# A change to a kernel

A Trainium2 kernel in raw Bass. Each change is traced through the code before it is run; then its result is given, and at the end why.

## The inputs

From the reference program:

~~~python
D_MODEL = 1024
BATCH = 1
SEQ = 512
DEPTH = 1
HG_HEADS = 4
HG_HEAD_K = 128
HG_HEAD_V = 128
HG_KEY = HG_HEADS * HG_HEAD_K
HG_VAL = HG_HEADS * HG_HEAD_V
GLA_HEADS = 4
GLA_HEAD_K = 64
GLA_HEAD_V = 128
GLA_KEY = GLA_HEADS * GLA_HEAD_K
GLA_VAL = GLA_HEADS * GLA_HEAD_V
GLA_GATE_RANK = 16
GLA_GATE_NORMALIZER = 16.0
MIX_WIDTH = HG_VAL + GLA_VAL
IN_SPLITS = (HG_KEY, HG_KEY, HG_VAL, HG_VAL, GLA_KEY, GLA_KEY, GLA_VAL, GLA_GATE_RANK, GLA_VAL)
IN_WIDTH = sum(IN_SPLITS)
CHUNK = 64
PEER_HEADS = 8
PEER_N_KEYS = 128
PEER_N_EXPERTS = PEER_N_KEYS * PEER_N_KEYS
PEER_QUERY_DIM = 256
PEER_HALF = PEER_QUERY_DIM // 2
PEER_TOPK = 16
PEER_BLOCK = 128
EPS = 1e-6
D_MIX = D_MODEL
HEAD_DIM = 64
RET_WIDTH = D_MIX // 2
SB_WIDTH = D_MIX - RET_WIDTH
N_RET_HEADS = RET_WIDTH // HEAD_DIM
N_SB_HEADS = SB_WIDTH // HEAD_DIM
RET_CHUNK = 128
SB_BLOCK = 128
ROPE_BASE = 10000.0
IN_COLS = 4 * RET_WIDTH + 3 * SB_WIDTH
N_KEYS = 128
N_EXPERTS = N_KEYS * N_KEYS
def setup_inputs(seed=0):
    out = dict(first_inputs(seed))
    for name, value in second_inputs(seed + 1).items():
        if name != "x":
            out[name + "_2"] = value
    return out
def setup_inputs(seed=0):
    import zlib
    import numpy as np
    out = dict(_drawn_inputs(seed))
    spreads = {}
    factors = {'hg_lower_logits': 3.486,
     'hg_norm_g': 2.736,
     'sb_q_gain_2': 2.977,
     'sb_k_gain_2': 3.081,
     'gla_norm_g': 3.164,
     'norm2_g': 2.691}
    for name, (base, spread) in spreads.items():
        noise = np.random.default_rng([zlib.crc32(name.encode()), seed]).standard_normal(out[name].shape)
        drawn = base * np.exp(spread * noise) if base else spread * noise
        out[name] = __import__('jax').numpy.asarray(drawn.astype(out[name].dtype))
    for name, factor in factors.items():
        out[name] = (out[name] * factor).astype(out[name].dtype)
    return out
~~~

## The kernel

This version passes the check below. Parts that the changes do not touch are left out, as marked.

~~~python
from contextlib import ExitStack
import numpy as np
import concourse.bass as bass
from concourse import mybir
F32 = mybir.dt.float32
U32 = mybir.dt.uint32
I32 = mybir.dt.int32
ALU = mybir.AluOpType
ACT = mybir.ActivationFunctionType
AX_X = mybir.AxisListType.X
P = 128
D = 1024
KC = D // P
SEQ = 512
NT = SEQ // P
SEC = 512
CHUNK = 64
NCH = SEQ // CHUNK
# ... lines 19 to 25 stand in the diff
NEG = -3.0e38
TWO_PI = 6.283185307179586
ROUND = 12582912.0
def constants():
# ... lines 30 to 36 left out
    return {
        "c_ident": np.eye(P, dtype=np.float32),
        "c_levels": np.stack(levels, 1).astype(np.float32).reshape(P, NLEV * P),
        "c_reset": np.broadcast_to((np.arange(SEQ) % CHUNK != 0).astype(np.float32), (P, SEQ)).copy(),
        "c_sticks": np.stack([-(j >= i).astype(np.float32), -np.ones((P, P), np.float32),
# ... lines 42 to 47 stand in the diff
    def __init__(self, eng, sem):
        self.eng, self.sem, self.n = eng, sem, 0
    def restart(self):
        self.eng.sem_clear(self.sem)
        self.n = 0
    def __call__(self, ins):
        self.n += 1
        ins.then_inc(self.sem, 1)
        self.eng.wait_ge(self.sem, self.n)
class Seen:
    def __init__(self, eng):
        self.eng, self.n = eng, {}
    def next(self, sem, by=1):
        self.n[sem.name] = self.n.get(sem.name, 0) + by
        self.eng.wait_ge(sem, self.n[sem.name])
def build(nc, a, out, mod_dram, two_pi):
    with ExitStack() as ctx:
        def sb(name, cols, dt=F32):
            return ctx.enter_context(nc.sbuf_tensor(name, [P, cols], dt))[:, :]
        def sem(name):
            return ctx.enter_context(nc.semaphore(name))
        psum = ctx.enter_context(nc.psum_tensor("psum", [P, 8 * 512], F32))[:, :]
        ps = [psum[:, n * 512:(n + 1) * 512] for n in range(8)]
        x = sb("x", NT * D).rearrange("p (t d) -> p t d", t=NT)
        hn = sb("hn", NT * D).rearrange("p (t d) -> p t d", t=NT)
        hT_ = sb("hT", NT * D)
        hT = hT_.rearrange("p (k n) -> p k n", k=KC)
        w_ = sb("w", 2 * KC * SEC)
        wsec = [w_[:, s * KC * SEC:(s + 1) * KC * SEC].rearrange("p (k n) -> p k n", k=KC) for s in range(2)]
        big = sb("big", 64 * 256)
        modm = sb("mod", 6 * D)
        mod = modm.rearrange("p (r d) -> p r d", r=6)
        rows = sb("rows", 3 * D).rearrange("p (r d) -> p r d", r=3)
        tmp = sb("tmp", 12 * 256)
        srow = sb("srow", 1024)
        lev_ = sb("levels", NLEV * P)
        ident = sb("ident", P)
        small = sb("small", 256)
        def part(base, at_kib, kib, dt=F32):
            v = base[:, int(at_kib * 256):int((at_kib + kib) * 256)]
            return v if dt == F32 else v.bitcast(dt)
# ... lines 89 to 102 left out
        tot = part(small, 0, 0.1875)
        offs = part(rows[:, 2, :], 2, 0.5625).rearrange("p (l g c) -> p l g c", l=3, g=6)
        levels = lev_
# ... lines 106 to 112 stand in the diff
        tv = part(modm, 2, 0.125).rearrange("p (s k) -> p s k", s=2)
        ti = part(modm, 2.125, 0.125, U32)
# ... lines 115 to 123 stand in the diff
        paf = part(tmp, 1.5, 0.5)
        ia = part(tmp, 2, 0.5)
        ib = part(tmp, 2.5, 0.5)
        idf = part(tmp, 3, 0.5)
        idx = part(tmp, 4, 2, U32)
        gate = part(tmp, 6, 2)
# ... lines 130 to 147 left out
        freq = small[:, 208:240]
        iota = small[:, 240:256]
        ss = small[:, 0:32]
        var = small[:, 32:64]
# ... lines 152 to 170 stand in the diff
        row_in = sem("rows_landed")
# ... lines 172 to 184 left out
        x_ready = sem("x_ready")
# ... lines 186 to 200 left out
        top_ready = sem("experts_chosen")
        u_in = [sem(f"u_landed{b}") for b in range(RING)]
        v_in = [sem(f"v_landed{b}") for b in range(RING)]
        u_free, v_free = sem("u_slots_free"), sem("v_slots_free")
        act_in, act_out, c8_ready = sem("gelu_wanted"), sem("gelu_ready"), sem("weights_of_group_ready")
# ... lines 206 to 212 left out
        sp_ready = sem("stays_ready")
# ... lines 214 to 219 stand in the diff
            return [(w, s * SEC) for s in range(k)]
# ... lines 221 to 223 left out
        order += cols(a["ada_w_2"], 12) + cols(a["w_out"], 2) + cols(a["peer_w_q"], 4)
        order += cols(a["w_in_2"], 7) + cols(a["w_out_2"], 2) + cols(a["peer_w_query_2"], 4)
        outputs = [0 if ADA <= n < ADA + 12 else 4 for n in range(len(order))]
# ... lines 227 to 232 stand in the diff
        def _(sp):
            def load_section(n):
                w, at = order[n]
                if n >= 2:
                    if ADA <= n - 2 < ADA + 12:
                        sp.wait_ge(ada_done, n - 1 - ADA)
# ... lines 239 to 244 stand in the diff
            sp.dma_start(ident, a["c_ident"]).then_inc(cst_in, 16)
# ... lines 246 to 251 stand in the diff
            with nc.allow_non_contiguous_dma(reason="a few hundred values, one to a partition"):
                sp.dma_start(lb3[:, 0:2, :], a["hg_lower_logits"].rearrange("r (h p) -> p r h", p=P)).then_inc(cst_in, 16)
                sp.dma_start(bg, a["gla_b_gate"].rearrange("(h p) -> p h", p=P)).then_inc(cst_in, 16)
                sp.dma_start(ccol[:, 0:KC], a["c_2"].rearrange("(k p) -> p k", p=P)).then_inc(cst_in, 16)
                sp.dma_start(pos, a["positions_2"].rearrange("(t p) -> p t", p=P)).then_inc(cst_in, 16)
            sp.dma_start(srow[:, 0:128], a["hg_norm_g"].partition_broadcast(P)).then_inc(cst_in, 16)
            sp.dma_start(srow[:, 128:256], a["gla_norm_g"].partition_broadcast(P)).then_inc(cst_in, 16)
# ... lines 259 to 272 left out
            sp.dma_start(keysT, layer_keys[0].rearrange("d (m n) -> d m n", m=16)).then_inc(keys_in, 16)
# ... lines 274 to 282 stand in the diff
            sp.dma_start(srow[:, 0:512], a["ret_norm_gain_2"].partition_broadcast(P)).then_inc(row_in, 16)
            sp.dma_start(srow[:, 512:576], a["sb_q_gain_2"].partition_broadcast(P)).then_inc(row_in, 16)
# ... lines 285 to 297 stand in the diff
            sp.wait_ge(pv_used, 8 + 16)
# ... lines 299 to 304 stand in the diff
            sp.wait_ge(out_done, 16 * NT)
        @block.tensor
        def _(pe):
            seen = Seen(pe)
# ... lines 309 to 320 left out
            def project_tokens():
                w = section()
                for t in range(NT):
                    bank = next_bank()
                    for k in range(KC):
                        last = nc.tensor.matmul(bank, hT[:, k, t * P:(t + 1) * P], w[:, k, :], start=k == 0, stop=k == KC - 1)
                    last.then_inc(pj_done, 1)
            def project_columns():
                w = section()
                for c in range(SEC // P):
                    bank = next_bank()
                    for k in range(KC):
                        last = nc.tensor.matmul(bank, w[:, k, c * P:(c + 1) * P], hT[:, k, :], start=k == 0, stop=k == KC - 1)
                    last.then_inc(pj_done, 1)
            def transpose4(blocks):
# ... lines 336 to 339 left out
                for b, s in enumerate(blocks):
                    last = nc.tensor.transpose(ps[2 + n % 2][:, b * P:(b + 1) * P], s, ident)
# ... lines 342 to 351 left out
            def queries(layer):
                pe.wait_ge(keys_in, 16 * (2 + layer))
                def scores_of(m):
# ... lines 355 to 357 left out
                    if m >= 2:
                        pe.wait_ge(sc_used, 16 * layer + m - 1)
                    for t in range(NT):
                        last = nc.tensor.matmul(ps[4 + m % 2][:, t * P:(t + 1) * P], qst[m % 2][:, t * P:(t + 1) * P],
                                                keysT[:, m, :], start=True, stop=True)
                    last.then_inc(sc_done, 1)
                for s in range(4):
                    w = section()
                    for c in range(4):
                        bank = next_bank()
                        for k in range(KC):
                            last = nc.tensor.matmul(bank, w[:, k, c * P:(c + 1) * P], hT[:, k, :],
                                                    start=k == 0, stop=k == KC - 1)
                        last.then_inc(pj_done, 1)
# ... lines 372 to 378 stand in the diff
            project_tokens()
            project_tokens()
            project_columns()
            for k in range(KC):
                last = nc.tensor.matmul(ps[4][0:16, :], w_low[:, k, :], hT[:, k, :], start=k == 0, stop=k == KC - 1)
            last.then_inc(low_done, 1)
            project_tokens()
            seen.next(low_copied)
            for c in range(2):
                last = nc.tensor.matmul(ps[5 + c], w_up[:, c * P:(c + 1) * P], glow, start=True, stop=True)
            last.then_inc(low_done, 1)
            project_tokens()
            def mix1(g, h, prt):
# ... lines 392 to 399 left out
                for t in range(NT):
# ... lines 401 to 404 left out
                    for l in range(NLEV):
                        lhs, rhs = (qk[2 + l], qk[2 + l]) if l < NLEV - 1 else (kT[:, g, :], qT[:, g, :])
                        last = nc.tensor.matmul(ps[4 + 2 * (n % 2) + l // 4][:, (l % 4) * P:(l % 4 + 1) * P],
                                                lhs[prt][:, tt], rhs[prt][:, tt], start=True, stop=True)
                    last.then_inc(lev_done, 1)
            def values(h, st, v_of, width, first=False):
                if not first:
                    seen.next(pv_used)
                for t in range(NT):
                    for j in range(t + 1):
                        last = nc.tensor.matmul(ps[0][:, t * width:(t + 1) * width], st[:, j, t * P:(t + 1) * P], v_of(j),
# ... lines 416 to 422 left out
            def modulation(n):
# ... lines 424 to 429 left out
                nc.tensor.matmul(ps[1][0:1, :], ones[0:1, 0:1], ada_b, start=False, stop=True).then_inc(ada_done, 1)
# ... lines 431 to 443 left out
            seen.next(pv_used)
            transpose_tokens()
            project_tokens()
            project_tokens()
            transpose_tokens()
            queries(0)
            transpose_tokens()
            def project_and_turn():
                w = section()
                for t in range(NT):
                    bank = next_bank()
                    for k in range(KC):
                        last = nc.tensor.matmul(bank, hT[:, k, t * P:(t + 1) * P], w[:, k, :], start=k == 0, stop=k == KC - 1)
                    last.then_inc(pj_done, 1)
# ... lines 458 to 493 left out
            for n in range(8 * NT + 1):
                h, j = n // NT, NT - 1 - n % NT
                if n < 8 * NT:
                    if n >= 2:
                        pe.wait_ge(z_used, n - 1)
                    score(h, j, ps[4 + n % 2], True, True).then_inc(z_done, 1)
                if n >= 1:
# ... lines 501 to 507 left out
                    for i in range(NT - 1, j - 1, -1):
                        last = nc.tensor.matmul(bank[:, (i - j) * P:SEQ - j * P], sticks[:, 0 if i == j else 1, :],
                                                stay[h % 2][:, i, i * P:SEQ], start=False, stop=i == j)
                    last.then_inc(ar_done, 1)
# ... lines 512 to 514 left out
            seen.next(pv_used)
            transpose_tokens()
            project_tokens()
# ... lines 518 to 526 stand in the diff
                n_out[0] += 1
                act.wait_ge(pj_done, n + 1)
                return ps[n % 2], pj_free[n % 2]
            def skip(k):
                n_out[0] += k
            def turned(dst):
# ... lines 533 to 535 left out
                nc.scalar.activation(dst, ps[2 + n % 2].rearrange("p (c n) -> p c n", c=4), ACT.Copy).then_inc(tr_free[n % 2], 1)
# ... lines 537 to 540 left out
            def root(n):
                seen.next(var_ready)
                nc.scalar.activation(std[:, 0:n], var[:, 0:n], ACT.Sqrt).then_inc(std_ready, 1)
            def squares(t):
                nc.scalar.activation(hn[:, t, :], x[:, t, :], ACT.Square, accum_out=ss[:, t:t + 1]).then_inc(ss_done, 1)
            def head_out(h, width, at, done):
                act.wait_ge(pv_done, done)
                nc.scalar.activation(hn[:, :, at + h * width:at + (h + 1) * width],
                                     ps[0][:, 0:NT * width].rearrange("p (t n) -> p t n", t=NT), ACT.Copy).then_inc(pv_used, 1)
            for t in range(NT):
# ... lines 551 to 557 stand in the diff
            turn_tokens()
            for c in range(4):
# ... lines 560 to 564 left out
            for t in range(NT):
                bank, free = projected()
                nc.scalar.activation(v1[:, 0, t, :], bank, ACT.Copy).then_inc(free, 1)
# ... lines 568 to 573 left out
            for c in range(4):
                bank, free = projected()
                dst = qT[:, 4 + c, :] if c < 2 else kT[:, 2 + c, :]
                nc.scalar.activation(dst, bank, ACT.Copy, scale=64 ** -0.5 if c < 2 else 1.0).then_inc(free, 1)
# ... lines 578 to 633 left out
            def queries(layer):
                for m in range(16):
                    bank, free = projected()
                    if m >= 2:
                        act.wait_ge(sc_done, 16 * layer + m - 1)
                    nc.scalar.activation(qst[m % 2], bank, ACT.Copy).then_inc(free, 1)
            def gate_exp(t):
                seen.next(dve_to_act)
# ... lines 642 to 660 stand in the diff
            nc.scalar.activation(sin, ang, ACT.Sin).then_inc(act_to_dve, 1)
            nc.scalar.activation(cos, ang, ACT.Sin, scale=0.5).then_inc(act_to_dve, 1)
            for t in range(NT):
                squares(t)
# ... lines 665 to 670 left out
            for t in range(NT):
                bank, free = projected()
                nc.scalar.activation(rv[:, t, :], bank, ACT.Copy).then_inc(free, 1)
# ... lines 674 to 690 left out
            for n in range(8 * NT + 1):
                h, j = n // NT, NT - 1 - n % NT
                if n < 8 * NT:
# ... lines 694 to 700 left out
                    nc.scalar.activation(l, l, ACT.Ln, bias=1.0).then_inc(ln_ready, 1)
                if n >= 1:
# ... lines 703 to 707 left out
                    nc.scalar.activation(st1[h % 2][:, j, j * P:SEQ], ps[6 + m % 2][:, 0:SEQ - j * P], ACT.Exp).then_inc(w_exp, 1)
# ... lines 709 to 714 left out
            queries(1)
# ... lines 716 to 722 stand in the diff
                while len(v.shape) < len(shape):
# ... lines 724 to 732 left out
            def rstd(n, count):
                ts(var[:, 0:n], ss[:, 0:n], 1.0 / count, EPS, ALU.mult, ALU.add).then_inc(var_ready, 1)
# ... lines 735 to 741 left out
            def normed(gain, shift=None):
                seen.next(ss_done, NT)
                rstd(NT, D)
                for t in range(NT):
                    last = stt(hn[:, t, :], x[:, t, :], rs[:, t:t + 1], gain, ALU.mult, ALU.mult)
                    if shift is not None:
                        step(last)
                        last = tt(hn[:, t, :], hn[:, t, :], shift, ALU.add)
                    last.then_inc(src_ready, 1)
            step(nc.vector.memset(ones, 1.0))
# ... lines 752 to 758 stand in the diff
            seen.next(act_to_dve)
            step(tt(lb3[:, 4, :], lb3[:, 4, :], lb3[:, 3, :], ALU.add))
# ... lines 761 to 764 left out
            for c in range(4):
# ... lines 766 to 768 left out
                ts(kT[:, c, :], cum[:, c, :], -1.0, 1.0, ALU.mult, ALU.add).then_inc(dve_to_act, 1)
# ... lines 770 to 772 left out
            for c in range(2):
                dve.wait_ge(low_done, 2)
                ts(cum[:, 4 + c, :], ps[5 + c], bg[:, c:c + 1], None, ALU.add).then_inc(dve_to_act, 1)
# ... lines 776 to 854 left out
            for t in range(NT):
# ... lines 856 to 860 left out
                for m in range(2):
# ... lines 862 to 864 left out
                    last = tt(half, half, sg1[:, m, t, :], ALU.mult)
                last.then_inc(src_ready, 1)
            skip(24)
            assert n_out[0] == before[7], (n_out, before[7])
            for s in range(2):
                for t in range(NT):
                    bank, free, _ = projected()
                    xs = x[:, t, s * SEC:(s + 1) * SEC]
                    tt(xs, xs, bank, ALU.add).then_inc(free, 1)
            normed(rows[:, 1, :])
            def peer(layer):
                skip(16)
                for m in range(16):
                    dve.wait_ge(sc_done, 16 * layer + m + 1)
# ... lines 879 to 902 stand in the diff
                step(nc.vector.match_replace(src, values[:, 0:8], src, NEG))
# ... lines 904 to 910 stand in the diff
                        tv[:, 1, :].unsqueeze(1).to_broadcast([P, TOPK, TOPK]), ALU.add))
                top16(step, cand, hb, hp)
                step(nc.vector.tensor_copy(tif[:, bass.ds(h * (2 * TOPK), 2 * TOPK)], ti))
                step(nc.vector.tensor_copy(bp[:, bass.ds(h * TOPK, TOPK)], hp))
                step(ts(bv[:, bass.ds(h * TOPK, TOPK)], hb, hb[:, 0:1], None, ALU.subtract))
            def numbers_and_gates(t):
                oh3 = onehot.rearrange("p (s k) -> p s k", k=TOPK)
                oh4 = onehot.rearrange("p (h s k) -> p h s k", h=NH, k=TOPK)
                ti4 = tif.rearrange("p (h s k) -> p h s k", h=NH, s=2)
                it = iota.unsqueeze(1).to_broadcast([P, SLOTS, TOPK])
                gt = gate[:, t * SLOTS:(t + 1) * SLOTS]
                gt3 = gt.rearrange("p (h k) -> p h k", k=TOPK)
                nc.vector.tensor_copy(gt, bv).then_inc(dve_to_act, 1)
                for m, dst in ((0, ia), (1, ib)):
                    if m == 0:
                        step(ts(pai, bp, 4, None, ALU.logical_shift_right))
                    else:
                        step(ts(pai, bp, 15, None, ALU.bitwise_and))
                    step(nc.vector.tensor_copy(paf, pai))
                    step(tt(oh3, spread(paf, [P, SLOTS, TOPK]), it, ALU.is_equal))
                    step(tt(oh4, oh4, ti4[:, :, m, :].unsqueeze(2).to_broadcast([P, NH, TOPK, TOPK]), ALU.mult))
                    step(nc.vector.tensor_reduce(dst, oh3, AX_X, ALU.add))
                step(stt(idf, ia, float(NKEY), ib, ALU.mult, ALU.add))
                step(nc.vector.tensor_copy(idx[:, t * SLOTS:(t + 1) * SLOTS], idf))
                seen.next(act_to_dve)
# ... lines 936 to 960 stand in the diff
                    seen.next(ss_done)
                    if t:
                        step(nc.vector.tensor_copy(ss[:, 0:1], ss[:, t:t + 1]))
# ... lines 964 to 971 stand in the diff
            peer(0)
# ... lines 973 to 979 left out
            ts(ang, ang, 3.1415925, -3.1415925, ALU.min, ALU.max).then_inc(dve_to_act, 1)
# ... lines 981 to 1068 left out
            for s in range(2):
                for t in range(NT):
# ... lines 1071 to 1073 left out
                    tt(x[:, t, cs], x[:, t, cs], t3, ALU.add).then_inc(free, 1)
                    dve.wait_ge(free, count)
            normed(rows[:, 1, :], mod[:, 3, :])
            peer(1)
# ... lines 1078 to 1086 stand in the diff
                            slot_free = [pool.to_reg(i * (2 * RING) + ((base + j) * RING + b + 1)) for b in range(RING)]
                            nc.gpsimd.tensor_copy(i8[j], idx[:, bass.ds(i * (2 * RING) + (t * SLOTS + j * RING), RING)])\
                                .then_inc(c_pool, 1)
                            copied = pool.to_reg(i * 2 + (base + j + 1))
                            pool.wait_ge(top_ready, chosen)
                            pool.wait_ge(c_pool, copied)
                            for table, ring, free, landed in ((layer_u, ur, u_free, u_in), (layer_v, vr, v_free, v_in)):
                                for b in range(RING):
                                    pool.wait_ge(top_ready, chosen)
# ... lines 1096 to 1103 left out
def kernel(**inputs):
# ... lines 1105 to 1107 left out
    data = {}
    for name in _INPUTS:
        v = np.ascontiguousarray(inputs[name])
        if name != "norm_f_g" and name != "hg_lower_logits" and v.shape[0] == 1:
            v = v[0]
# ... lines 1113 to 1118 stand in the diff
    out = nc.dram_tensor("out_y", (SEQ, D), F32, kind="ExternalOutput").ap()
    mod_dram = nc.dram_tensor("modulation", (1, 6 * D), F32, kind="Internal").ap()
# ... lines 1121 to 1123 left out
~~~

## The check

Each version is built for the chip and then run in the instruction-level simulator with its race detector on. The run must end, and the outputs must be finite and agree with the reference within bounds. A version can fail by a data race, a semaphore race, a deadlock, NaN or inf, wrong values, a read of memory that it has not written, or a refusal by the build. The simulator fills memory that was never written with NaN and refuses most reads of bytes that still belong to an earlier tile.

## Change 1, to the kernel above

~~~diff
--- before.py
+++ after.py
@@ -19,7 +19,18 @@
 EPS = 1e-6
 NH, TOPK, NKEY = 8, 16, 128
 SLOTS = NH * TOPK
-RING = 8
+RING = 4
+GATHERED = (0, 1)
+DENSE = (2, 3)
+ND = len(DENSE) * P
+QUARTERS = 4
+QA = NKEY // QUARTERS
+BODIES = 8
+BLOCKS = QA // BODIES
+BATCH = 4
+BATCHES = ND // BATCH // BODIES
+STEP_GROUPS = len(GATHERED) * (NH * TOPK // RING) // (QUARTERS * BODIES)
+AHEAD = 4
 GROUPS = SLOTS // RING
 IN_TILE = (64, 32, 16, 8, 4, 2, 1)
 NLEV = len(IN_TILE) + 1
@@ -42,6 +53,7 @@
                               (j < i).astype(np.float32)], 1).reshape(P, 3 * P),
         "c_decay": decay.astype(np.float32),
         "c_freq": np.broadcast_to((10000.0 ** (-np.arange(32) / 32)).astype(np.float32), (P, 32)).copy(),
+        "c_keys": np.broadcast_to(np.arange(P, dtype=np.float32), (P, P)).copy(),
         "c_iota": np.broadcast_to(np.arange(16, dtype=np.float32), (P, 16)).copy(),
     }, (split, rest, float(np.float32(TWO_PI - split - rest)))
 class Chain:
@@ -106,7 +118,6 @@
         s_all = part(big, 0, 32)
         keysT = part(big, 32, 8).rearrange("p (m n) -> p m n", m=16)
         qst = [part(big, 40 + 2 * b, 2) for b in range(2)]
-        s_kept = part(w_, 0, 32)
         onehot = part(modm, 8, 8)
         stage = part(modm, 0, 1).rearrange("p (s n) -> p s n", s=2)
         cand = part(modm, 1, 1)
@@ -115,9 +126,17 @@
         hb = part(modm, 2.25, 0.0625)
         hp = part(modm, 2.3125, 0.0625, U32)
         tif = part(modm, 3, 1)
-        ur = [part(big, 4 * b, 4) for b in range(RING)]
-        vr = [part(big, 32 + 4 * b, 4) for b in range(RING)]
-        y = part(tmp, 8, 4)
+        ur = [part(w_, 4 * b, 4) for b in range(RING)]
+        vr = [part(w_, 16 + 4 * b, 4) for b in range(RING)]
+        gates = [part(big, 32 - 32 * b, 32) for b in range(2)]
+        ub = [part(modm, 4 * b, 4).rearrange("p (k n) -> p k n", k=KC) for b in range(2)]
+        vb = [part(modm, 8 + 4 * b, 4) for b in range(2)]
+        zero_row = modm[0:1, 4096:4608]
+        iaT, nibT, gT = [hT[:, n, 0:ND] for n in range(3)]
+        zg = [hT[:, 3 + n, 0:ND] for n in range(4)]
+        ga = [hT[:, 7, b * 128:(b + 1) * 128].rearrange("p (t a) -> p t a", t=BATCH) for b in range(2)]
+        hits = [part(lev_, 2 * b, 2) for b in range(2)]
+        y = ysum = part(tmp, 8, 4)
         bv = part(tmp, 0, 0.5)
         bp = part(tmp, 0.5, 0.5, U32)
         pai = part(tmp, 1, 0.5, U32)
@@ -152,19 +171,21 @@
         std = small[:, 64:96]
         rs = small[:, 96:128]
         nt_ = small[:, 128:160]
-        a8 = small[:, 160:168]
-        g8 = small[:, 168:176]
-        c8 = small[:, 176:184]
-        i8 = [small[:, 184 + 8 * b:192 + 8 * b].bitcast(U32) for b in range(2)]
+        a8, g8, c8 = [small[:, n:n + RING] for n in (160, 168, 176)]
+        i8 = [small[:, 184 + 8 * b:184 + 8 * b + RING].bitcast(U32) for b in range(2)]
         ccol = sb("ccol", 64)
         lb = sb("lb", 64)
         lb3 = lb[:, 0:24].rearrange("p (r h) -> p r h", r=6)
         bg = lb[:, 32:34]
+        keyno = sb("key_numbers", P)
+        picks = sb("picks", 3 * BATCH * BATCHES).rearrange("p (r t) -> p r t", r=3)
+        y_dense = [psum[:, n * D:(n + 1) * D] for n in range(len(DENSE))]
         sticks = lev_[:, 0:3 * P].rearrange("p (m n) -> p m n", m=3)
         ada_b = srow[0:1, 512:1024]
         mod_row = rows[0:1, 2, 0:SEC]
         ones = sb("ones", P)
         c_top, c_dve, c_act, c_pool = sem("choice_step"), sem("dve_step"), sem("act_step"), sem("pool_step")
+        c_spread, c_picks = sem("spread_step"), sem("picks_step")
         x_in = sem("x_landed")
         cst_in = sem("constants_landed")
         keys_in = sem("keys_landed")
@@ -214,6 +235,17 @@
         ar_done = sem("stick_logs_summed")
         w_exp = sem("weights_raised")
         wt_ready = sem("weights_ready")
+        picks_ready = sem("dense_picks_ready")
+        picks_turned = sem("dense_picks_turned")
+        picks_copied = sem("dense_picks_copied")
+        all_chosen = sem("all_experts_chosen")
+        ub_in = [sem(f"u_block_landed{b}") for b in range(2)]
+        vb_in = [sem(f"v_block_landed{b}") for b in range(2)]
+        blk_done, blk_gelu = sem("block_multiplied"), sem("block_gelu_ready")
+        blk_ready, blk_summed = sem("block_weighed"), sem("block_summed")
+        hit_ready, ga_ready = sem("second_keys_spread"), sem("first_keys_spread")
+        ga_used, ga_copied = sem("gates_multiplied"), sem("gates_copied")
+        dense_done = sem("dense_done")
         out_ready = sem("out_ready")
         out_done = sem("out_stored")
         def cols(w, k):
@@ -227,6 +259,7 @@
         before = [sum(outputs[:n]) for n in range(len(order) + 1)]
         layer_u = [a["peer_u"], a["peer_down_2"]]
         layer_v = [a["peer_v"], a["peer_up_2"]]
+        layer_uT = [a["uT"], a["uT_2"]]
         layer_keys = [a["keysT"], a["keysT_2"]]
         block = ctx.enter_context(nc.Block())
         @block.sync
@@ -239,6 +272,17 @@
                     else:
                         sp.wait_ge(pj_done, before[n - 1])
                 sp.dma_start(wsec[n % 2], w[:, at:at + SEC].rearrange("(k p) n -> p k n", p=P)).then_inc(w_landed[n % 2], 16)
+            def expert_blocks(layer):
+                sp.wait_ge(all_chosen, layer + 1)
+                with sp.Fori(0, NKEY // 2) as i:
+                    for b in range(2):
+                        n = i * 2 + b
+                        at = layer * NKEY + AHEAD - 1 + b
+                        sp.wait_ge(blk_done, i * 2 + at)
+                        sp.dma_start(ub[b], layer_uT[layer][:, bass.ds(i * (2 * D) + b * D, D)]
+                                     .rearrange("p (k n) -> p k n", k=KC)).then_inc(ub_in[b], 16)
+                        sp.wait_ge(blk_summed, i * 2 + at)
+                        sp.dma_start(vb[b], layer_v[layer][bass.ds(i * (2 * P) + b * P, P), :]).then_inc(vb_in[b], 16)
             for t in range(NT):
                 sp.dma_start(x[:, t, :], a["x"][t * P:(t + 1) * P, :]).then_inc(x_in, 16)
             sp.dma_start(rows[:, 0, :], a["norm1_g"].partition_broadcast(P)).then_inc(row_in, 16)
@@ -246,6 +290,7 @@
             sp.dma_start(levels, a["c_levels"]).then_inc(cst_in, 16)
             sp.dma_start(reset, a["c_reset"]).then_inc(cst_in, 16)
             sp.dma_start(iota, a["c_iota"]).then_inc(cst_in, 16)
+            sp.dma_start(keyno, a["c_keys"]).then_inc(cst_in, 16)
             sp.dma_start(freq, a["c_freq"]).then_inc(cst_in, 16)
             sp.dma_start(w_low, a["w_in"][:, 3072:3088].rearrange("(k p) n -> p k n", p=P)).then_inc(cst_in, 16)
             sp.dma_start(w_up, a["gla_w_gate_up"]).then_inc(cst_in, 16)
@@ -274,9 +319,12 @@
             sp.dma_start(rows[:, 2, :], a["norm_f_g"].partition_broadcast(P)).then_inc(keys_in, 16)
             for n in range(ADA + 14, ADA + 18):
                 load_section(n)
-            sp.wait_ge(top_ready, NT)
+            expert_blocks(0)
+            sp.wait_ge(dense_done, 1)
+            sp.wait_ge(v_free, RING + len(GATHERED) * SLOTS)
             sp.dma_start(modm, mod_dram[0, :].partition_broadcast(P)).then_inc(mod_in, 16)
             load_section(25)
+            load_section(26)
             sp.wait_ge(src_ready, 3 * NT)
             sp.dma_start(rows[:, 0, :], a["norm1_gain_2"].partition_broadcast(P)).then_inc(row_in, 16)
             sp.dma_start(rows[:, 1, :], a["norm2_gain_2"].partition_broadcast(P)).then_inc(row_in, 16)
@@ -285,13 +333,13 @@
             sp.dma_start(srow[:, 576:640], a["sb_k_gain_2"].partition_broadcast(P)).then_inc(row_in, 16)
             sp.dma_start(srow[:, 640:704], a["sb_out_gain_2"].partition_broadcast(P)).then_inc(row_in, 16)
             sp.dma_start(lev_[:, 0:3 * P], a["c_sticks"]).then_inc(row_in, 16)
-            for n in range(26, 32):
+            for n in range(27, 32):
                 load_section(n)
             for h in range(8):
                 if h >= 2:
                     sp.wait_ge(wt_ready, NT * (h - 1))
                 else:
-                    sp.wait_ge(v_free, RING + NT * SLOTS)
+                    sp.wait_ge(blk_ready, NKEY)
                 sp.dma_start(dec[h % 2], a["c_decay"][h]).then_inc(dec_in[h % 2], 16)
             load_section(32)
             load_section(33)
@@ -299,6 +347,7 @@
             sp.dma_start(keysT, layer_keys[1].rearrange("d (m n) -> d m n", m=16)).then_inc(keys_in, 16)
             for n in range(34, 38):
                 load_section(n)
+            expert_blocks(1)
             for t in range(NT):
                 sp.wait_ge(out_ready, t + 1)
                 sp.dma_start(out[t * P:(t + 1) * P, :], x[:, t, :]).then_inc(out_done, 16)
@@ -372,7 +421,77 @@
                         if 4 * s + c:
                             scores_of(4 * s + c - 1)
                 scores_of(15)
-            seen.next(cst_in, 16 * 13)
+            def dense_experts(layer):
+                for n in range(len(DENSE)):
+                    pe.wait_ge(picks_ready, len(DENSE) * layer + n + 1)
+                    for r, v in enumerate((ia, ib, gate[:, DENSE[n] * SLOTS:(DENSE[n] + 1) * SLOTS])):
+                        last = nc.tensor.transpose(ps[6 + n][:, r * P:(r + 1) * P], v, ident)
+                    last.then_inc(picks_turned, 1)
+                pe.wait_ge(picks_copied, layer + 1)
+                turned = layer + 1
+                def held(s, value):
+                    pe.wait_ge(picks_copied, turned)
+                    pe.wait_ge(s, value)
+                def spread_batch(q, i, n):
+                    at = (layer * QUARTERS + q) * BODIES * BATCHES + n
+                    held(hit_ready, i * BATCHES + (at + 1))
+                    held(ga_ready, i * BATCHES + (at + 1))
+                    if n % 4 == 0:
+                        held(ga_copied, i * 2 + ((layer * QUARTERS + q) * BODIES * 2 + n // 4 + AHEAD - 1))
+                    for j in range(BATCH):
+                        c = (n % 4 * BATCH + j) * QA
+                        last = nc.tensor.matmul(ps[6 + n // 4][:, c:c + QA], hits[n % 2][:, j * P:(j + 1) * P],
+                                                ga[n % 2][:, j, :], start=True, stop=True)
+                    last.then_inc(ga_used, 1)
+                def block_in(e, i):
+                    at = layer * NKEY + e
+                    held(ub_in[e % 2], i * (BLOCKS * 8) + (16 * (at // 2) + 16))
+                    held(blk_gelu, i * BLOCKS + (at + AHEAD - 1))
+                    for k in range(KC):
+                        last = nc.tensor.matmul(ps[4 + e % 2][:, 0:ND], ub[e % 2][:, k, :], hT[:, k, ND:SEQ],
+                                                start=k == 0, stop=k == KC - 1)
+                    last.then_inc(blk_done, 1)
+                def block_out(e, i):
+                    at = layer * NKEY + e
+                    held(vb_in[e % 2], i * (BLOCKS * 8) + (16 * (at // 2) + 16))
+                    held(blk_ready, i * BLOCKS + (at + 1))
+                    for n in range(len(DENSE)):
+                        for c in range(2):
+                            last = nc.tensor.matmul(y_dense[n][:, c * 512:(c + 1) * 512], zg[e % 4][:, n * P:(n + 1) * P],
+                                                    vb[e % 2][:, c * 512:(c + 1) * 512], start=False, stop=False)
+                    last.then_inc(blk_summed, 1)
+                with pe.Fori(0, BODIES) as i:
+                    for n in range(BATCHES):
+                        spread_batch(0, i, n)
+                pe.wait_ge(all_chosen, layer + 1)
+                for b in range(4):
+                    nc.tensor.matmul(ps[b], ones[0:1, :], zero_row, start=True, stop=False)
+                block_in(0, 0)
+                block_in(1, 0)
+                def step_(q, i, last_step=False):
+                    for j in range(BLOCKS):
+                        e = q * QA + j
+                        if not (last_step and j >= BLOCKS - 2):
+                            block_in(e + 2, i)
+                        block_out(e, i)
+                        if q + 1 < QUARTERS:
+                            spread_batch(q + 1, i, 2 * j)
+                            spread_batch(q + 1, i, 2 * j + 1)
+                for q in range(QUARTERS):
+                    last = q == QUARTERS - 1
+                    with pe.Fori(0, BODIES - last) as i:
+                        step_(q, i)
+                    if last:
+                        step_(q, BODIES - 1, True)
+                for b in range(4):
+                    done = nc.tensor.matmul(ps[b], ones[0:1, :], zero_row, start=False, stop=True)
+                done.then_inc(dense_done, 1)
+                if layer == 0:
+                    pe.wait_ge(x_ready, NT)
+            pe.sem_inc(blk_done, AHEAD)
+            pe.sem_inc(blk_summed, AHEAD)
+            pe.sem_inc(ga_used, AHEAD)
+            seen.next(cst_in, 16 * 14)
             transpose_tokens()
             project_columns()
             project_columns()
@@ -518,9 +637,10 @@
             project_tokens()
             transpose_tokens()
             queries(1)
+            dense_experts(1)
         @block.scalar
         def _(act):
-            seen, step = Seen(act), Chain(act, c_act)
+            seen, step, steps = Seen(act), Chain(act, c_act), Chain(act, c_spread)
             n_out, n_tr = [0], [0]
             def projected():
                 n = n_out[0]
@@ -551,7 +671,7 @@
                 act.wait_ge(x_in, 16 * NT)
                 squares(t)
             root(NT)
-            act.wait_ge(cst_in, 16 * 13)
+            act.wait_ge(cst_in, 16 * 14)
             nc.scalar.activation(ccol[:, KC:2 * KC], ccol[:, 0:KC], ACT.Silu).then_inc(act_to_dve, 1)
             seen.next(dve_to_act)
             nc.scalar.activation(lb3[:, 3:5, :], lb3[:, 0:2, :], ACT.Exp).then_inc(act_to_dve, 1)
@@ -642,19 +762,79 @@
                 nc.scalar.activation(gate[:, t * SLOTS:(t + 1) * SLOTS], gate[:, t * SLOTS:(t + 1) * SLOTS], ACT.Exp)\
                     .then_inc(act_to_dve, 1)
             def peer_acts(layer):
-                gate_exp(0)
-                for t in range(NT):
-                    for part_ in range(2):
-                        base = (layer * NT + t) * GROUPS + part_ * NH
-                        with act.Fori(0, NH) as i:
-                            act.wait_ge(act_in, i + (base + 1))
-                            nc.scalar.activation(g8, a8, ACT.Gelu).then_inc(act_out, 1)
-                        if part_ == 0 and t < NT - 1:
-                            gate_exp(t + 1)
-                    if layer == 0:
+                for n, t in enumerate(DENSE):
+                    gate_exp(t)
+                    act.wait_ge(picks_turned, len(DENSE) * layer + n + 1)
+                    cols = slice(n * P, (n + 1) * P)
+                    nc.scalar.activation(iaT[:, cols], ps[6 + n][:, 0:P], ACT.Copy)
+                    nc.scalar.activation(nibT[:, cols], ps[6 + n][:, P:2 * P], ACT.Copy, scale=-1.0)
+                    last = nc.scalar.activation(gT[:, cols], ps[6 + n][:, 2 * P:3 * P], ACT.Copy)
+                last.then_inc(picks_copied, 1)
+                act.wait_ge(picks_copied, layer + 1)
+                def held(s, value):
+                    act.wait_ge(picks_copied, layer + 1)
+                    act.wait_ge(s, value)
+                def step_picks(q, i):
+                    steps.restart()
+                    steps(nc.scalar.activation(picks[:, 2, :], nibT[:, bass.ds(i * (BATCH * BATCHES), BATCH * BATCHES)], ACT.Copy))
+                def spread_batch(q, i, n):
+                    at = (layer * QUARTERS + q) * BODIES * BATCHES + n
+                    held(ga_used, i * BATCHES + (at + AHEAD - 1))
+                    for j in range(BATCH):
+                        last = nc.scalar.activation(hits[n % 2][:, j * P:(j + 1) * P], keyno, ACT.Abs,
+                                                    bias=picks[:, 2, n * BATCH + j:n * BATCH + j + 1])
+                    steps(last)
+                    nc.scalar.activation(hits[n % 2], hits[n % 2], ACT.Relu, scale=-1.0, bias=1.0).then_inc(hit_ready, 1)
+                    if n % 4 == 3:
+                        held(ga_used, i * BATCHES + (at + AHEAD + 1))
+                        g3 = gates[q % 2].rearrange("p (a t) -> p a t", t=ND)
+                        nc.scalar.activation(g3[:, :, bass.ds(i * (BATCH * BATCHES) + n // 4 * 16, 16)],
+                                             ps[6 + n // 4].rearrange("p (t a) -> p a t", a=QA), ACT.Copy).then_inc(ga_copied, 1)
+                def block_gelu(e, i):
+                    at = layer * NKEY + e
+                    held(blk_summed, i * BLOCKS + (at + 1))
+                    held(blk_done, i * BLOCKS + (at + AHEAD + 1))
+                    nc.scalar.activation(zg[e % 4], ps[4 + e % 2][:, 0:ND], ACT.Gelu).then_inc(blk_gelu, 1)
+                def group_gelu(g, i):
+                    act.wait_ge(act_in, i * STEP_GROUPS + (g + 1))
+                    nc.scalar.activation(g8, a8, ACT.Gelu).then_inc(act_out, 1)
+                with act.Fori(0, BODIES) as i:
+                    step_picks(0, i)
+                    for n in range(BATCHES):
+                        spread_batch(0, i, n)
+                for t in GATHERED:
+                    gate_exp(t)
+                block_gelu(0, 0)
+                block_gelu(1, 0)
+                def step_(q, i, last_step=False):
+                    if q + 1 < QUARTERS:
+                        step_picks(q + 1, i)
+                    for j in range(BLOCKS):
+                        e = q * QA + j
+                        if not (last_step and j >= BLOCKS - 2):
+                            block_gelu(e + 2, i)
+                        if q + 1 < QUARTERS:
+                            spread_batch(q + 1, i, 2 * j)
+                            spread_batch(q + 1, i, 2 * j + 1)
+                        if j % 2 == 0:
+                            group_gelu((layer * QUARTERS + q) * BODIES * STEP_GROUPS + j // 2, i)
+                for q in range(QUARTERS):
+                    last = q == QUARTERS - 1
+                    with act.Fori(0, BODIES - last) as i:
+                        step_(q, i)
+                    if last:
+                        step_(q, BODIES - 1, True)
+                    if layer == 0 and q % 2:
+                        seen.next(x_ready)
+                        squares(q // 2)
+                        root(1)
+                if layer == 0:
+                    for t in DENSE:
                         seen.next(x_ready)
                         squares(t)
                         root(1)
+            act.sem_inc(blk_gelu, AHEAD)
+            act.sem_inc(ga_copied, AHEAD)
             queries(0)
             peer_acts(0)
             seen.next(dve_to_act)
@@ -716,7 +896,7 @@
             peer_acts(1)
         @block.vector
         def _(dve):
-            seen, step, chosen = Seen(dve), Chain(dve, c_dve), Chain(dve, c_top)
+            seen, step, chosen, spreads = Seen(dve), Chain(dve, c_dve), Chain(dve, c_top), Chain(dve, c_picks)
             n_out = [0]
             tt, ts, stt = nc.vector.tensor_tensor, nc.vector.tensor_scalar, nc.vector.scalar_tensor_tensor
             def spread(v, shape):
@@ -752,7 +932,7 @@
             dve.wait_ge(row_in, 32)
             normed(rows[:, 0, :])
             seen.next(act_to_dve)
-            dve.wait_ge(cst_in, 16 * 13)
+            dve.wait_ge(cst_in, 16 * 14)
             step(tt(lb3[:, 2, :], lb3[:, 0, :], lb3[:, 1, :], ALU.max))
             step(tt(lb3[:, 0, :], lb3[:, 0, :], lb3[:, 2, :], ALU.subtract))
             tt(lb3[:, 1, :], lb3[:, 1, :], lb3[:, 2, :], ALU.subtract).then_inc(dve_to_act, 1)
@@ -879,24 +1059,63 @@
                     nc.vector.tensor_copy(s_all.rearrange("p (t m n) -> p t m n", t=NT, m=16)[:, :, m, :],
                                           ps[4 + m % 2].rearrange("p (t n) -> p t n", t=NT)).then_inc(sc_used, 1)
                 dve.wait_ge(sc_used, 16 * (layer + 1))
-                step(nc.vector.tensor_copy(s_kept, s_all))
-                with dve.Fori(0, NH) as h:
-                    chosen.restart()
-                    head_experts(0, h, chosen)
-                numbers_and_gates(0)
-                for t in range(NT):
-                    step(nc.vector.memset(y, 0.0))
-                    with dve.Fori(0, NH) as i:
-                        if t < NT - 1:
-                            chosen.restart()
-                        group(layer, t, 0, i)
-                        if t < NT - 1:
-                            head_experts(t + 1, i, chosen)
-                    if t < NT - 1:
-                        numbers_and_gates(t + 1)
-                    with dve.Fori(0, GROUPS - NH) as i:
-                        group(layer, t, NH, i)
-                    finish_tile(layer, t)
+                for n, t in enumerate(DENSE + GATHERED):
+                    with dve.Fori(0, NH) as h:
+                        chosen.restart()
+                        head_experts(t, h, chosen)
+                    if t in DENSE and n:
+                        dve.wait_ge(picks_turned, len(DENSE) * layer + n)
+                    if t == GATHERED[0]:
+                        dve.wait_ge(picks_turned, len(DENSE) * (layer + 1))
+                    numbers_and_gates(t)
+                step(nc.vector.memset(zero_row, 0.0))
+                dve.sem_inc(all_chosen, 1)
+                dve.wait_ge(picks_copied, layer + 1)
+                def step_picks(q, i):
+                    spreads.restart()
+                    spreads(nc.vector.tensor_copy(picks[:, 0, :], iaT[:, bass.ds(i * (BATCH * BATCHES), BATCH * BATCHES)]))
+                    spreads(nc.vector.tensor_copy(picks[:, 1, :], gT[:, bass.ds(i * (BATCH * BATCHES), BATCH * BATCHES)]))
+                def spread_batch(q, i, n):
+                    at = (layer * QUARTERS + q) * BODIES * BATCHES + n
+                    dve.wait_ge(ga_used, i * BATCHES + (at + AHEAD - 1))
+                    for j in range(BATCH):
+                        c = n * BATCH + j
+                        last = ts(ga[n % 2][:, j, :], keyno[:, q * QA:(q + 1) * QA], picks[:, 0, c:c + 1], picks[:, 1, c:c + 1],
+                                  ALU.is_equal, ALU.mult)
+                    last.then_inc(ga_ready, 1)
+                    if n == BATCHES - 1:
+                        dve.wait_ge(ga_ready, i * BATCHES + (at + 1))
+                def weigh_block(q, j, i):
+                    at = layer * NKEY + q * QA + j
+                    dve.wait_ge(blk_gelu, i * BLOCKS + (at + AHEAD + 1))
+                    z = zg[j % 4]
+                    tt(z, z, gates[q % 2][:, bass.ds(i * (BLOCKS * ND) + j * ND, ND)], ALU.mult).then_inc(blk_ready, 1)
+                with dve.Fori(0, BODIES) as i:
+                    step_picks(0, i)
+                    for n in range(BATCHES):
+                        spread_batch(0, i, n)
+                for q in range(QUARTERS):
+                    t = q // 2
+                    if q % 2 == 0:
+                        step(nc.vector.memset(y, 0.0))
+                    dve.wait_ge(ga_copied, AHEAD + (layer * QUARTERS + q + 1) * BODIES * 2)
+                    with dve.Fori(0, BODIES) as i:
+                        if q + 1 < QUARTERS:
+                            step_picks(q + 1, i)
+                        for g in range(STEP_GROUPS):
+                            at = (q % 2) * BODIES * STEP_GROUPS + g
+                            def meanwhile(j):
+                                weigh_block(q, j, i)
+                                if q + 1 < QUARTERS:
+                                    spread_batch(q + 1, i, 2 * j)
+                                    spread_batch(q + 1, i, 2 * j + 1)
+                            group(layer, t, at, i, lambda: meanwhile(2 * g))
+                            meanwhile(2 * g + 1)
+                    if q % 2:
+                        finish_tile(layer, t, y)
+                dve.wait_ge(dense_done, layer + 1)
+                for n, t in enumerate(DENSE):
+                    finish_tile(layer, t, y_dense[n])
             def top16(step, src, values, places):
                 step(nc.vector.max(values[:, 0:8], src))
                 step(nc.vector.max_index(places[:, 0:8], values[:, 0:8], src))
@@ -904,7 +1123,7 @@
                 step(nc.vector.max(values[:, 8:16], src))
                 step(nc.vector.max_index(places[:, 8:16], values[:, 8:16], src))
             def head_experts(t, h, step):
-                step(nc.vector.tensor_copy(stage.rearrange("p s n -> p (s n)"), s_kept[:, bass.ds(h * 256 + t * 2048, 256)]))
+                step(nc.vector.tensor_copy(stage.rearrange("p s n -> p (s n)"), s_all[:, bass.ds(h * 256 + t * 2048, 256)]))
                 for m in range(2):
                     top16(step, stage[:, m, :], tv[:, m, :], ti[:, m * TOPK:(m + 1) * TOPK])
                 step(tt(cand.rearrange("p (a b) -> p a b", a=TOPK), spread(tv[:, 0, :], [P, TOPK, TOPK]),
@@ -936,25 +1155,26 @@
                 step(nc.vector.tensor_reduce(ss[:, 0:NH], gt3, AX_X, ALU.add))
                 step(nc.vector.reciprocal(rs[:, 0:NH], ss[:, 0:NH]))
                 step(tt(gt3, gt3, spread(rs[:, 0:NH], [P, NH, TOPK]), ALU.mult))
-                dve.sem_inc(top_ready, 1)
-            def group(layer, t, at, i):
-                base = (layer * NT + t) * GROUPS + at
+                dve.sem_inc(picks_ready if t in DENSE else top_ready, 1)
+            def group(layer, t, at, i, meanwhile):
+                base = (layer * len(GATHERED) + t) * GROUPS + at
                 for b in range(RING):
-                    dve.wait_ge(u_in[b], i * 16 + 16 * (base + 1))
+                    dve.wait_ge(u_in[b], i * (16 * STEP_GROUPS) + 16 * (base + 1))
                     nc.vector.tensor_tensor_reduce(out=ur[b], in0=ur[b], in1=hn[:, t, :], scale=1.0, scalar=0.0,
                                                    op0=ALU.mult, op1=ALU.add, accum_out=a8[:, b:b + 1])\
                         .then_inc(u_free, 1)
-                dve.wait_ge(u_free, i * RING + (RING * (base + 2)))
+                dve.wait_ge(u_free, i * (RING * STEP_GROUPS) + (RING * (base + 2)))
                 dve.sem_inc(act_in, 1)
-                dve.wait_ge(act_out, i + (base + 1))
-                nc.vector.tensor_tensor(c8, g8, gate[:, bass.ds(i * RING + (t * SLOTS + at * RING), RING)], ALU.mult)\
+                meanwhile()
+                dve.wait_ge(act_out, i * STEP_GROUPS + (base + 1))
+                nc.vector.tensor_tensor(c8, g8, gate[:, bass.ds(i * (RING * STEP_GROUPS) + (t * SLOTS + at * RING), RING)], ALU.mult)\
                     .then_inc(c8_ready, 1)
-                dve.wait_ge(c8_ready, i + (base + 1))
+                dve.wait_ge(c8_ready, i * STEP_GROUPS + (base + 1))
                 for b in range(RING):
-                    dve.wait_ge(v_in[b], i * 16 + 16 * (base + 1))
+                    dve.wait_ge(v_in[b], i * (16 * STEP_GROUPS) + 16 * (base + 1))
                     stt(y, vr[b], c8[:, b:b + 1], y, ALU.mult, ALU.add).then_inc(v_free, 1)
-                    dve.wait_ge(v_free, i * RING + (RING * (base + 1) + b + 1))
-            def finish_tile(layer, t):
+                    dve.wait_ge(v_free, i * (RING * STEP_GROUPS) + (RING * (base + 1) + b + 1))
+            def finish_tile(layer, t, y):
                 if layer == 0:
                     tt(x[:, t, :], x[:, t, :], y, ALU.add).then_inc(x_ready, 1)
                     dve.wait_ge(x_ready, t + 1)
@@ -964,8 +1184,8 @@
                     rstd(1, D)
                     step(stt(x[:, t, :], x[:, t, :], rs[:, 0:1], rows[:, 2, :], ALU.mult, ALU.mult))
                 else:
-                    step(tt(y, y, mod[:, 5, :], ALU.mult))
-                    tt(x[:, t, :], x[:, t, :], y, ALU.add).then_inc(out_ready, 1)
+                    step(tt(ysum, y, mod[:, 5, :], ALU.mult))
+                    tt(x[:, t, :], x[:, t, :], ysum, ALU.add).then_inc(out_ready, 1)
                     dve.wait_ge(out_ready, t + 1)
             dve.sem_inc(u_free, RING)
             dve.sem_inc(v_free, RING)
@@ -1078,9 +1298,9 @@
         @block.gpsimd
         def _(pool):
             for layer in range(2):
-                for t in range(NT):
-                    base = (layer * NT + t) * GROUPS
-                    chosen = layer * NT + t + 1
+                for t in GATHERED:
+                    base = (layer * len(GATHERED) + t) * GROUPS
+                    chosen = layer * len(GATHERED) + t + 1
                     pool.wait_ge(top_ready, chosen)
                     with pool.Fori(0, GROUPS // 2) as i:
                         for j in range(2):
@@ -1113,6 +1333,8 @@
         data[name] = v
     for name, key in (("peer_sub_keys", "keysT"), ("peer_sub_keys_2", "keysT_2")):
         data[key] = np.ascontiguousarray(np.asarray(inputs[name])[0].transpose(3, 0, 1, 2).reshape(P, 16 * NKEY))
+    for name, key in (("peer_u", "uT"), ("peer_down_2", "uT_2")):
+        data[key] = np.ascontiguousarray(data[name].reshape(NKEY, NKEY, KC, P).transpose(3, 0, 2, 1).reshape(P, NKEY * D))
     data.update(consts)
     nc = bacc.Bacc("TRN2", target_bir_lowering=False, num_devices=1)
     aps = {k: nc.dram_tensor(f"in_{k}", v.shape, mybir.dt.from_np(v.dtype), kind="ExternalInput").ap() for k, v in data.items()}
~~~

### Trace

1. Hunks in order.
- Constants: `RING` 8 to 4; `GATHERED = (0, 1)`, `DENSE = (2, 3)`, `ND` 256, `QA` 32, `BODIES` 8, `BLOCKS` 4, `BATCHES` 8, `STEP_GROUPS` 2, `AHEAD` 4.
- `c_keys` is added; `s_kept` is removed.
- Buffers: `ur`/`vr` move to `w_`; `gates` in `big`; `ub`, `vb`, `zero_row` in `modm`; `iaT`, `nibT`, `gT`, `zg`, `ga` in `hT`; `hits` in `lev_`; new `keyno`, `picks`; `y_dense` in banks 0-3.
- About eighteen new semaphores, among them `picks_*`, `all_chosen`, `blk_*`, `hit_ready`, `ga_*`, `dense_done`.
- SP: `expert_blocks`, the `c_keys` load, moved section loads, changed waits before `modm` and `dec`.
- PE: `dense_experts` and initial credits. ACT: new `peer_acts`. DVE: new tail of `peer`, `group`, `finish_tile`.
- Pool gathers only tiles 0 and 1. Host data gains `uT`.

2. Buffer extents. `w_` holds 2*8*512 floats, 32 KiB; `ur` takes 0-16 KiB and `vr` 16-32. `lev_` is 1024 floats, 4 KiB, exactly two `hits`. `modm` is 24 KiB: `ub` 0-8, `vb` 8-16, `zero_row` 16-18. Each gate buffer is 32*256 floats, 32 KiB, two in the 64 KiB `big`. All fit.

3. Does a gather land in `w_` while PE still reads query weights? Pool waits `top_ready`. DVE raises it after `dve.wait_ge(sc_used, 16 * (layer + 1))`, and those scores follow every projection. SP reloads sections 25 and 26 only after `sp.wait_ge(v_free, RING + len(GATHERED) * SLOTS)`, the last gathered use. This closes.

4. Expert blocks. SP loads `ub[0]` on `blk_done >= 3`, `ub[1]` on 4, and the third on 5, which is block 0 multiplied, since `pe.sem_inc(blk_done, AHEAD)` starts the count at 4. `vb` follows `blk_summed` likewise. For PE, `block_in(2)` needs `blk_gelu >= 2 + 3`, block 0's gelu, before bank 4 is reused. For ACT, `zg[0]` is reused at e = 4 on `blk_summed >= 5`, block 0 summed. The counts agree in later bodies, where `i*4` is added on each.

5. Transposed picks. PE waits `picks_ready`, turns `ia`, `ib` and the gates into bank 6+n, and raises `picks_turned`. Could DVE overwrite `ia` too early? Tile 3's `numbers_and_gates` is preceded by `dve.wait_ge(picks_turned, len(DENSE) * layer + n)`, value 1, and tile 0's by value 2. Those overwrites are closed.

6. Order on DVE after the scores, layer 0. The loop is `for n, t in enumerate(DENSE + GATHERED)`, so tiles 2, 3, 0, 1. Each trip calls `numbers_and_gates(t)`, which copies `gt` with `.then_inc(dve_to_act, 1)` and later stops at `seen.next(act_to_dve)` until ACT has done that tile's `gate_exp`. Only after all four trips come `dve.sem_inc(all_chosen, 1)`, then `with dve.Fori(0, BODIES)` with `spread_batch(0, i, n)`, whose `last.then_inc(ga_ready, 1)` is the only printed increment of `ga_ready`.

7. Order on ACT. `for n, t in enumerate(DENSE)` runs `gate_exp(2)` and `gate_exp(3)`, with the bank copies after each, then `picks_copied`. Next comes `with act.Fori(0, BODIES)` doing `step_picks(0, i)` and eight `spread_batch(0, i, n)`. Only after that loop comes `for t in GATHERED: gate_exp(t)`. So the exps of tiles 0 and 1 stand behind the whole first spread phase.

8. Can ACT finish that phase without DVE? Its `spread_batch` begins with `held(ga_used, i * BATCHES + (at + AHEAD - 1))`. With layer 0, q 0, i 0: n = 0 asks 3 and n = 1 asks 4; both are met by `pe.sem_inc(ga_used, AHEAD)`. At n = 2 it asks 5, so PE must have finished batch 0.

9. Can PE finish batch 0? Its `spread_batch(0, 0, 0)` runs `held(hit_ready, 1)`, met by ACT's first Relu, then `held(ga_ready, 1)`. No initial credit is printed for `ga_ready`: the added `sem_inc` lines that give initial credits cover `blk_done`, `blk_summed`, `ga_used`, `blk_gelu` and `ga_copied`. PE therefore waits for DVE's first spread batch.

10. Can DVE reach it? DVE passes tiles 2 and 3, because `gate_exp(2)` and `gate_exp(3)` each raise `act_to_dve` and PE turns the picks. On tile 0 it passes `picks_turned >= 2`, issues the gate copy, and stops at `seen.next(act_to_dve)` for the third exp of this phase. That increment comes from ACT's `gate_exp(0)`, placed after the spread loop.

11. Could a spare count free it? `Seen.next` adds one per call and waits for the exact running total. Printed increments of `act_to_dve` before this point are one per expected wait; some earlier lines are left out, but a surplus there would also have let the starting kernel read gates before their exp. Within this phase, ACT gives two increments before its loop and DVE asks for a third. Could ACT pass the loop early? Its waits are unconditional and instructions issue in the queue's order.

12. The cycle is DVE waiting on ACT's `gate_exp(0)`, ACT at n = 2 waiting on `ga_used` 5, and PE waiting on `ga_ready` 1 from DVE. The Trainium skill's debugging page names an unsatisfiable set of semaphore waits as a usual kernel-level cause of a hang.

13. Remaining places. In the steady loop, DVE's `meanwhile` stands between `act_in` and the `act_out` wait, and ACT's two `group_gelu` calls in a body follow spreads n = 0, 1 and n = 0 to 5, whose batches DVE issues before the matching `act_out` wait; no cycle appears there. `y_dense` accumulates into banks that `start=True` matmuls set first, and is read after `dense_done`. SP's `expert_blocks(0)` waits for `all_chosen`, so it stalls behind the same cycle and frees nothing.

14. Forecast: the cycle depends on no timing. It is met in layer 0 on every schedule, before any dense block is multiplied, so no wrong value or later race can precede it. A hang is expected.

Verdict before the run: it deadlocks (chance of passing: 4 in 100).

### Result

The version deadlocked.

~~~text
DeadlockException: Deadlock detected!
simulate(): machine quiescent with 24 timeline(s) still parked — deadlock:
  core 0 I-10534: parked on SemWait { wait: SyncWait { sync_type: semaphore, id: 143, ant_name: Some("experts_chosen"), wait_mode: sem_ge_imm, wait_value: Some(1), wait_reg: None }, receive_overhead_ns: 8 }
  core 0 I-1627: parked on SemWait { wait: SyncWait { sync_type: semaphore, id: 121, ant_name: Some("to_transpose"), wait_mode: sem_ge_imm, wait_value: Some(13), wait_reg: None }, receive_overhead_ns: 12 }
  core 0 I-174: parked on SemWait { wait: SyncWait { sync_type: semaphore, id: 171, ant_name: Some("all_experts_chosen"), wait_mode: sem_ge_imm, wait_value: Some(1), wait_reg: None }, receive_overhead_ns: 0 }
  core 0 I-4266: parked on SemWait { wait: SyncWait { sync_type: semaphore, id: 169, ant_name: Some("dense_picks_turned"), wait_mode: sem_ge_imm, wait_value: Some(1), wait_reg: None }, receive_overhead_ns: 8 }
  core 0 I-7203: parked on SemWait { wait: SyncWait { sync_type: semaphore, id: 169, ant_name: Some("dense_picks_turned"), wait_mode: sem_ge_imm, wait_value: Some(1), wait_reg: None }, receive_overhead_ns: 7 }
[cut]
~~~

## Trying a fix

The printed part of the message, which is cut, parks two waits on `dense_picks_turned` at 1: ACT's after `gate_exp(2)`, and DVE's before tile 3's `numbers_and_gates`. Only PE's `dense_experts` raises it. Another wait asks `to_transpose` for 13, likely PE's `transpose_tokens()` after `queries(0)`. The change calls `dense_experts(1)` but never `dense_experts(0)`, so PE runs past the phase; Pool's wait for `experts_chosen` and SP's for `all_experts_chosen` then starve too. A repair must supply that call between `queries(0)` and `transpose_tokens()`, where PE's order matches that of ACT and DVE. The cycle of steps 6 to 12 was not yet reached, but the call exposes it: DVE's third exp needs ACT, ACT needs `ga_used` 5, PE needs `ga_ready` 1. So both gathered exps must precede ACT's first spread loop.

~~~diff
--- before.py
+++ after.py
@@ -567,4 +567,5 @@
             transpose_tokens()
             queries(0)
+            dense_experts(0)
             transpose_tokens()
             def project_and_turn():
@@ -799,10 +800,10 @@
                     act.wait_ge(act_in, i * STEP_GROUPS + (g + 1))
                     nc.scalar.activation(g8, a8, ACT.Gelu).then_inc(act_out, 1)
+                for t in GATHERED:
+                    gate_exp(t)
                 with act.Fori(0, BODIES) as i:
                     step_picks(0, i)
                     for n in range(BATCHES):
                         spread_batch(0, i, n)
-                for t in GATHERED:
-                    gate_exp(t)
                 block_gelu(0, 0)
                 block_gelu(1, 0)
~~~

PE now turns the picks of layer 0, and ACT finishes all four exps before it needs `ga_used` 5, so DVE can reach its first `ga_ready`. The counts of the block and batch semaphores were followed over both layers and agree, and no buffer changes place. The risk is that the dense phase of layer 0 runs for the first time, so a race or a wrong value in it or beyond may have been hidden. Chance of passing: 77 in 100.

The patched version passed the check.

The run confirms both edits together on the simulator; neither was run alone, and the patched version was not run on a chip. They cure the fault. "both gathered exps must precede" is too strong: from the printed code, DVE's first spread loop could likely stand before tile 0's choice instead.

## Why change 1 failed

Two rules matter here, both read from the code; the first decides the failing run, and the second explains the patch's second edit. A wait needs an increment that some issued instruction makes; a Python function that is defined but not called for a layer issues nothing. And an engine's queue must not hold an increment behind a wait that itself depends on that increment through other engines.

Before the change, PE had no part in the experts between `queries(0)` and `transpose_tokens()`, so no call could be missing. ACT ran `gate_exp(0)` first of all, with no spread phase ahead of it.

A chip would hang too, since the Trainium skill's debugging page names unsatisfiable semaphore waits as a kernel-level cause.

The trace in hindsight. The outcome was forecast rightly by a cause that this run did not reach: the code holds a cycle of step 12's shape only in layer 1, where PE's call stands, and the run stops before it.
Step 5, "PE waits `picks_ready`, turns `ia`": false for layer 0; no call is made.
Step 9, "PE therefore waits for DVE's first spread batch": false for layer 0, where PE never calls `spread_batch`.
Step 10, "DVE passes tiles 2 and 3": it parks at tile 3 with `picks_turned` 0.
Step 11, "ACT gives two increments before its loop and DVE asks for a third": ACT gives one here, from `gate_exp(2)`, and DVE parks before it asks for a second. Its claim about earlier increments rested partly on left-out lines.
Step 12, "PE waiting on `ga_ready` 1 from DVE": false, since PE's layer 0 call is missing.
Step 13, "stalls behind the same cycle", and step 14, "met in layer 0 on every schedule": the cycle is never reached.
Step 4, "`i*4` is added on each": SP's waits add `i * 2`, the landed waits 32 per body.
The failing run left the buffer and count checks of the dense phase untested; the patched version ran that phase in both layers and passed.

To carry over. When a change adds a phase that several engines run once per layer, list for each engine the call for every layer before tracing the phase's inner waits.
